# A change to a kernel

A Trainium2 kernel in raw Bass. Each change is traced through the code before it is run; then its result is given, and at the end why.

## The inputs

From the reference program:

~~~python
D_MODEL = 1024
BATCH = 1
SEQ = 512
DEPTH = 2
N_MIXERS = 2
N_A = (DEPTH + N_MIXERS - 1) // N_MIXERS
N_B = DEPTH // N_MIXERS
RWKV_HEAD = 64
RWKV_HEADS = D_MODEL // RWKV_HEAD
D_DECAY_LORA = max(32, int(round(1.8 * D_MODEL ** 0.5 / 32)) * 32)
D_AAA_LORA = max(32, int(round(1.8 * D_MODEL ** 0.5 / 32)) * 32)
D_MV_LORA = max(32, int(round(1.3 * D_MODEL ** 0.5 / 32)) * 32)
D_GATE_LORA = max(32, int(round(0.6 * D_MODEL ** 0.8 / 32)) * 32)
GN_EPS = RWKV_HEAD * 1e-5
ATT_HEADS = 16
ATT_HEAD_DIM = D_MODEL // ATT_HEADS
KV_LATENT = 128
IDX_HEADS = 8
IDX_DIM = 64
TOPK_MAX = 256
TOPK_DIV = 4
Q_BLOCK = 128
DSA_PROJ = ATT_HEADS * ATT_HEAD_DIM + KV_LATENT + IDX_HEADS * IDX_DIM + IDX_DIM + IDX_HEADS
REL_BUCKETS = 32
REL_MAX_DIST = 128
FFN_HIDDEN = -(-8 * D_MODEL // (3 * 256)) * 256
DEEPNORM_ALPHA = (2 * DEPTH) ** 0.25
DEEPNORM_BETA = (8 * DEPTH) ** -0.25
LN_EPS = 1e-5
DEPTH_2 = 1
D_CONV = D_MODEL // 2
CONV_WIDTH = 31
M_INNER = D_MODEL // 2
def setup_inputs(seed=0):
    out = dict(first_inputs(seed))
    for name, value in second_inputs(seed + 1).items():
        if name != "x":
            out[name + "_2"] = value
    return out
def setup_inputs(seed=0):
    import zlib
    import numpy as np
    out = dict(_drawn_inputs(seed))
    spreads = {}
    factors = {'rwkv_w1': 8.0,
     'rwkv_w2': 8.0,
     'rwkv_a1': 4.34,
     'rwkv_a2': 4.394,
     'rwkv_k_k': 8.0,
     'rwkv_k_a': 5.073,
     'rwkv_lnx_g': 8.0,
     'rwkv_lnx_b': 7.549,
     'dsa_kv_norm': 8.0,
     'b_ada_2': 3.035,
     'g_norm1_2': 8.0,
     'conv_dw_b_2': 8.0,
     'conv_ln_g_2': 8.0,
     'conv_ln_b_2': 8.0,
     'qk_conv_b_2': 8.0,
     'm_norm_g_2': 8.0,
     'g_norm2_2': 4.995,
     'b_rg_2': 8.0,
     'b_re_2': 7.502,
     'g_final_2': 2.756}
    for name, (base, spread) in spreads.items():
        noise = np.random.default_rng([zlib.crc32(name.encode()), seed]).standard_normal(out[name].shape)
        drawn = base * np.exp(spread * noise) if base else spread * noise
        out[name] = __import__('jax').numpy.asarray(drawn.astype(out[name].dtype))
    for name, factor in factors.items():
        out[name] = (out[name] * factor).astype(out[name].dtype)
    return out
~~~

## The kernel

This version passes the check below. Parts that the changes do not touch are left out, as marked.

~~~python
import math
from contextlib import ExitStack
import concourse.bass as bass
import numpy as np
from concourse import mybir
from concourse.alu_op_type import AluOpType as ALU
F32 = mybir.dt.float32
I32 = mybir.dt.int32
U32 = mybir.dt.uint32
F32R = mybir.dt.float32r
ACT = mybir.ActivationFunctionType
AX = mybir.AxisListType
P = 128
D = 1024
T = 512
KD = D // P
NT = T // P
HALF = 512
# ... lines 19 to 25 left out
    def link(ins):
        count[0] += 1
        ins.then_inc(sem, 1)
        engine.wait_ge(sem, count[0])
    return link
def low_half(engine, low, x, high):
    return engine.tensor_tensor(low, x, high.bitcast(F32), ALU.subtract)
def matmul_halves(nc, out, w, x, start, stop, **kw):
    nc.tensor.matmul(out, w[0], x[0], start=start, stop=False, **kw)
    nc.tensor.matmul(out, w[0], x[1], start=False, stop=False, **kw)
    return nc.tensor.matmul(out, w[1], x[0], start=False, stop=stop, **kw)
class Room:
    def __init__(self, nc, ctx, phase):
        self.nc, self.ctx, self.phase = nc, ctx, phase
        self.sems = []
        ctx.callback(self.clear)
    def sb(self, name, shape, dt=F32):
        return self.ctx.enter_context(self.nc.sbuf_tensor(f"{self.phase}_{name}", shape, dt))
    def shared(self, *tiles):
        out = []
        for name, shape, dt in tiles[:-1]:
            with self.nc.sbuf_tensor(f"{self.phase}_{name}", shape, dt) as tile:
                out.append(tile)
        return *out, self.sb(*tiles[-1])
    def ps(self, name, shape):
        return self.ctx.enter_context(self.nc.psum_tensor(f"{self.phase}_{name}", shape, F32))
    def sem(self, name):
        sem = self.nc.alloc_semaphore(f"{self.phase}_{name}")
        self.sems.append(sem)
        return sem
    def clear(self):
        if self.sems:
            self.nc.all_engine_barrier()
            self.nc.clear_and_free_semaphores(self.sems)
            self.nc.all_engine_barrier()
def by_lane(vector):
    return vector.rearrange("(p k) -> p k", k=KD)
def spread(row, n=P):
    return row.rearrange("(a d) -> a d", a=1).broadcast_to([n, row.shape[0]])
def modulation(nc, conds, weights, biases, mods, N):
    BLOCKS = N // HALF
    RING = 4
# ... lines 68 to 70 left out
        room = Room(nc, ctx, "mod")
        ring = room.sb("ring", [P, RING, N])
        acc = room.sb("acc", [P, 2, N])
        row = room.sb("row", [1, N])
# ... lines 75 to 87 left out
        stored = room.sem("stored")
# ... lines 89 to 147 left out
def swiglu(nc, phase, x_in, mod, w_in, w_out, ln_g, ln_b, ident_dram, x_out, next_cond, next_w, next_b, next_mod):
    PAIRS = NF // 2
    PIECES = NF + 2
    PIECE = 6 * D // PIECES
    shift, scale, gate = (mod[n * D:(n + 1) * D] for n in (3, 4, 5))
    with ExitStack() as ctx:
        room = Room(nc, ctx, phase)
        x, nw, x_again = room.shared(("x", [P, NT, D], F32), ("nw", [P, 2, KD, PIECE], F32), ("x_again", [P, NT, D], F32))
# ... lines 156 to 164 left out
        ident = room.sb("ident", [P, P])
        sc = room.sb("sc", [P, KD])
        sh = room.sb("sh", [P, KD])
# ... lines 168 to 180 left out
        bank = [room.ps(f"bank{i}", [P, HALF]) for i in range(8)]
# ... lines 182 to 190 left out
        row = lambda v: v.rearrange("(a n) -> a n", a=1)
# ... lines 192 to 418 left out
HEADS = 16
HD = D // HEADS
CHUNK = 64
# ... lines 422 to 424 left out
def rwkv_project(nc, room, buf, x_in, mod, w, ident_dram):
    AR, BT, KT, V, G, PC, BON = (buf[n] for n in ("AR", "BT", "KT", "V", "G", "PC", "BON"))
    shift, scale = mod[0:D], mod[D:2 * D]
    hT = room.sb("hT", [P, KD, T + 1])
    xx = room.sb("xx", [P, KD, T])
    xs_own = room.sb("xs", [P, KD, T])
    ring = room.sb("ring", [P, 2, KD * HALF])
# ... lines 432 to 434 left out
    sc = room.sb("sc", [P, KD])
    sh = room.sb("sh", [P, KD])
# ... lines 437 to 439 left out
    ident = room.sb("ident", [P, P])
# ... lines 441 to 447 left out
    W0, A0, KK, KA, RK, KA1 = range(6)
# ... lines 449 to 462 left out
    bank = [room.ps(f"bank{i}", [P, HALF]) for i in range(8)]
# ... lines 464 to 468 left out
    ring_loaded = [room.sem(f"ring_loaded{i}") for i in range(2)]
# ... lines 470 to 473 left out
    h_done = room.sem("h_done")
    xs_done = room.sem("xs_done")
    job_done = room.sem("job_done")
# ... lines 477 to 480 left out
    steps = room.sem("steps")
# ... lines 482 to 487 left out
    jobs = [("Hw", 0), ("Ha", 0)] + [(n, q) for n in ("Z", "A", "R", "K", "V") for q in range(KD)]
# ... lines 489 to 491 left out
    for name, _ in jobs:
# ... lines 493 to 736 left out
def rwkv_chunks(nc, room, buf, Y, ident_dram, masks_dram):
    AR, BT, KT, V, PC = (buf[n] for n in ("AR", "BT", "KT", "V", "PC"))
# ... lines 739 to 744 left out
    ident = room.sb("ident", [P, P])
# ... lines 746 to 753 left out
    Z = room.sb("Z", [P, D])
    U = room.sb("U", [P, D])
    S = room.sb("S", [P, 2, KD, HD])
# ... lines 757 to 785 left out
    y_psum = room.sem("y_psum")
    y_done = room.sem("y_done")
    steps = room.sem("steps")
# ... lines 789 to 1008 left out
def rwkv_finish(nc, room, buf, Y, x_in, mod, w, ln_g, ln_b, ident_dram, x_out):
    V, G, BON = buf["V"], buf["G"], buf["BON"]
    w_out = buf["AR"][:, :, :, :].rearrange("p q a t -> p q (a t)")
# ... lines 1012 to 1019 left out
    ident = room.sb("ident", [P, P])
# ... lines 1021 to 1025 left out
    bank = [room.ps(f"bank{i}", [P, HALF]) for i in range(8)]
# ... lines 1027 to 1032 left out
    steps = room.sem("steps")
# ... lines 1034 to 1038 left out
    y_psum = room.sem("y_psum")
# ... lines 1040 to 1043 left out
    normed = room.sem("normed")
    stored = room.sem("stored")
# ... lines 1046 to 1136 left out
LATENT = 128
IDX_HEADS = 8
# ... lines 1139 to 1156 left out
def dsa(nc, x_in, mod, w, ln_g, ln_b, ident_dram, buckets_dram, causal_dram, rows_dram, skew_dram, x_out):
    shift, scale, gate = (mod[n * D:(n + 1) * D] for n in range(3))
# ... lines 1159 to 1162 left out
    NK = [P * (t + 1) for t in range(NT)]
    OFF = [sum(NK[:t]) for t in range(NT)]
    SEEN = sum(NK)
    with ExitStack() as ctx:
        room = Room(nc, ctx, "dsa")
        x = room.sb("x", [P, NT, D])
        hT = room.sb("hT", [P, KD, T])
# ... lines 1170 to 1173 left out
        w_out = wq[:, :, :].rearrange("p a (k n) -> p (a k) n", n=D)
# ... lines 1175 to 1184 left out
        bias = room.sb("bias", [P, HEADS, T])
# ... lines 1186 to 1188 left out
        L = room.sb("L", [P, 2, SEEN])
# ... lines 1190 to 1193 left out
        ident = room.sb("ident", [P, P])
# ... lines 1195 to 1198 left out
        sc = room.sb("sc", [P, KD])
        sh = room.sb("sh", [P, KD])
# ... lines 1201 to 1207 left out
        bank = [room.ps(f"bank{i}", [P, HALF]) for i in range(8)]
# ... lines 1209 to 1213 left out
        ring_loaded = [room.sem(f"ring_loaded{i}") for i in range(2)]
        w_in = w["w_in"].rearrange("(p k) n -> p k n", k=KD)
        jobs = [("tok", t) for t in range(NT)] + [("kidx", 0)] + [("qidx", q) for q in range(4)] + [("q", q) for q in range(KD)]
        number = {job: n for n, job in enumerate(jobs)}
        def ring(n):
            return wq[:, n, :].rearrange("p (k n) -> p k n", k=KD)
        with nc.Block() as block:
# ... lines 1221 to 1264 left out
            def _(pe):
# ... lines 1266 to 1318 left out
                def attend(h):
# ... lines 1320 to 1324 left out
                    for ks in range(NT):
                        bk, at = ((5, 0), (6, 0), (7, 0), (6, 384))[ks]
# ... lines 1327 to 1385 left out
            def _(act):
# ... lines 1387 to 1393 left out
                def take(name, q, out, part=slice(None), scale=1.0, signal=True):
                    n = number[(name, q)]
                    act.wait_ge(s["job_done"], n + 1)
                    ins = nc.scalar.activation(out, bank[n % 4][:, part], ACT.Copy, scale=scale)
                    if signal:
                        ins.then_inc(s["act_took"], 1)
# ... lines 1400 to 1423 left out
                for h in range(HEADS + 1):
# ... lines 1425 to 1433 left out
                    if h < HEADS:
                        for t in range(NT):
                            act.wait_ge(s["max_done"], NT * h + t + 1)
                            part = L[:, h % 2, OFF[t]:OFF[t] + NK[t]]
# ... lines 1438 to 1452 left out
            def _(dve):
# ... lines 1454 to 1469 left out
                for t in range(1, NT):
                    part = sel[:, OFF[t]:OFF[t] + NK[t]]
                    for i in range(IDX_HEADS):
                        dve.wait_ge(s["relu_done"], n + 1)
                        if i == 0:
                            ins = nc.vector.tensor_scalar(part, relu[:, n % 2, 0:NK[t]], widx[:, t, 0:1], None, ALU.mult)
                        else:
                            dve.wait_ge(s["relu_used"], n)
                            ins = nc.vector.scalar_tensor_tensor(out=part, in0=relu[:, n % 2, 0:NK[t]], scalar=widx[:, t, i:i + 1], in1=part,
# ... lines 1479 to 1484 left out
                for t in range(1, NT):
                    part = sel[:, OFF[t]:OFF[t] + NK[t]]
# ... lines 1487 to 1497 left out
                for h in range(HEADS):
                    for t in range(NT):
                        part = L[:, h % 2, OFF[t]:OFF[t] + NK[t]]
# ... lines 1501 to 1503 left out
                        nc.vector.tensor_tensor(part, bank[t][:, 0:NK[t]], bias[:, h, T - NK[t]:T], ALU.add).then_inc(s["l_taken"], 1)
# ... lines 1505 to 1511 left out
                deepnorm_rows(nc, dve, link, lambda t, j: bank[2 * (t % 3) + j], s["y_psum"], x, gt, y, st, mv, rstd,
                              s["var_done"], s["root"], s["scaled"])
PT_OFF = [0, T, 2 * T, T + 384]
def by_dist_tile(L):
    return L[0:HEADS, 0, 0:SKEW]
# ... lines 1517 to 1522 stand in the diff
CQ = D_CONV // P
RMS_EPS = 1e-6
def hybrid(nc, x_in, mod, w, ident_dram, upto_dram, pick_dram, x_out):
    shift, scale, gate = (mod[n * D:(n + 1) * D] for n in range(3))
    A0, B0, Q0, V0, O0, I0, F0, GA0, GB0 = np.cumsum([0, D_CONV, D_CONV, 2 * M_INNER, M_INNER, M_INNER, M_HEADS, M_HEADS, D]).tolist()
# ... lines 1528 to 1537 stand in the diff
        qkr = qkr_flat[:, :].rearrange("p (q t) -> p q t", q=KD)
        qk = room.sb("qk", [P, KD, T])
        v = room.sb("v", [P, NT, M_HEADS, M_DIM + 1])
        o = room.sb("o", [P, NT, M_INNER])
# ... lines 1542 to 1552 stand in the diff
        vec2 = room.sb("vec2", [P, KD, QK_WIDTH + 1])
        gates = room.sb("gates", [M_HEADS, 4, T])
        bif = room.sb("bif", [M_HEADS, 2])
        cols = room.sb("cols", [P, 2, NT, M_HEADS])
        den = room.sb("den", [P, NT * M_HEADS])
        st = room.sb("st", [P, 6])
        mv = room.sb("mv", [P, NT * M_HEADS, 2])
        rstd = room.sb("rstd", [P, NT * M_HEADS])
        norm_g = room.sb("norm_g", [P, M_INNER])
        ident = room.sb("ident", [P, P])
# ... lines 1563 to 1565 left out
        sc = room.sb("sc", [P, KD])
        sh = room.sb("sh", [P, KD])
        gn = room.sb("gn", [P, KD])
        gt = room.sb("gt", [P, D])
        ssq = room.sb("ssq", [P, NT])
        rs = room.sb("rs", [P, T])
        bank = [room.ps(f"bank{i}", [P, HALF]) for i in range(8)]
# ... lines 1573 to 1594 stand in the diff
                for t in range(NT):
                    sp.dma_start(x[:, t, :], x_in[t * P:(t + 1) * P, :]).then_inc(s["x_loaded"], 16)
# ... lines 1597 to 1607 stand in the diff
                sp.wait_ge(s["qkc_done"], KD)
# ... lines 1609 to 1619 stand in the diff
                for n in range(2):
                    pool.dma_start(bif[:, n:n + 1], w["b_if"][n * M_HEADS:(n + 1) * M_HEADS].rearrange("(h a) -> h a", a=1)).then_inc(s["v_loaded"], 16)
                pool.dma_start(gt[:, :], spread(gate)).then_inc(s["v_loaded"], 16)
                pool.dma_start(norm_g[:, :], spread(w["m_norm_g"])).then_inc(s["v_loaded"], 16)
            @block.tensor
            def _(pe):
                pe.wait_ge(s["rows_loaded"], 16 * 6)
                pe.wait_ge(s["c_loaded"], 16 * 3)
                for q in range(CQ):
                    nc.tensor.transpose(bank[7][:, q * NV:(q + 1) * NV], rows1[:, q * P:(q + 1) * P], ident[0:NV, 0:NV])
                n = QK_WIDTH + 1
                for q in range(KD):
                    last = nc.tensor.transpose(bank[7][:, CQ * NV + q * n:CQ * NV + (q + 1) * n], rows2[:, q * P:(q + 1) * P], ident[0:n, 0:n])
                last.then_inc(s["vec_psum"], 1)
                pe.wait_ge(s["vec_done"], 2)
                pe.wait_ge(s["xn_done"], NT)
                for k in range(KD):
# ... lines 1637 to 1664 stand in the diff
                pe.wait_ge(s["em_done"], 1)
                pe.wait_ge(s["g_done"], 1)
                for n, row in enumerate((0, 3)):
                    for t in range(NT):
                        last = nc.tensor.transpose(bank[7][:, (n * NT + t) * M_HEADS:(n * NT + t + 1) * M_HEADS],
                                                   gates[:, row, t * P:(t + 1) * P], ident[0:M_HEADS, 0:M_HEADS])
                last.then_inc(s["cols_psum"], 1)
                pe.wait_ge(s["cv_done"], CQ)
# ... lines 1673 to 1676 left out
                pe.wait_ge(s["sq_done"], CQ)
# ... lines 1678 to 1682 left out
                pe.wait_ge(s["act_took"], EARLY - 1)
                pe.wait_ge(s["var_in"], 1)
                def numerators(h):
# ... lines 1686 to 1689 left out
                    for t in range(NT):
                        for ks in range(t + 1):
                            at = (t % 2) * (M_DIM + 1)
# ... lines 1693 to 1728 left out
                pe.wait_ge(s["hmT_done"], CQ)
                for n in range(KD):
                    pe.wait_ge(s["ya_done"], KD + n - 3)
                    for q in range(CQ):
                        last = nc.tensor.matmul(bank[n % 4][:, :], w_mout[:, q, n * P:(n + 1) * P], hmT[:, q, :], start=(q == 0), stop=(q == CQ - 1))
                    last.then_inc(s["y_psum"], 1)
                pe.wait_ge(s["ya_done"], 2 * KD)
                pe.wait_ge(s["wo_loaded"], 32)
                for t in range(NT):
                    for j in range(2):
                        for n in range(KD):
                            last = nc.tensor.matmul(bank[2 * t + j][:, :], sga[:, n, t * P:(t + 1) * P], w_out[j][:, n, :],
                                                    start=(n == 0), stop=(n == KD - 1))
                        last.then_inc(s["y_psum"], 1)
            @block.scalar
            def _(act):
                act.dma_start(pm[0:WIDTH, 0, 0:D_CONV], w["conv_dw_w"]).then_inc(s["rows_loaded"], 16)
                for n, name in enumerate(("conv_dw_b", "conv_ln_g", "conv_ln_b")):
# ... lines 1747 to 1793 stand in the diff
                    act.wait_ge(s["cen_done"], CQ + q + 1)
                    nc.scalar.activation(cv[:, q, :], cv[:, q, :], ACT.Silu, bias=vec1[:, q, WIDTH + 2:WIDTH + 3],
                                         scale=vec1[:, q, WIDTH + 1:WIDTH + 2]).then_inc(s["u_done"], 1)
                for h in range(M_HEADS):
                    for ks in range(NT):
                        n = NT * h + ks
                        act.wait_ge(s["dist_done"], n + 1)
                        part = wgt[:, n % 2, ks * P:T]
                        nc.scalar.activation(part, part, ACT.Exp, scale=-1.0).then_inc(s["w_exp"], 1)
                    for n in range(EARLY + BESIDE * h, EARLY + BESIDE * (h + 1)):
                        take(n)
                act.wait_ge(s["mvar_done"], 1)
                nc.scalar.activation(rstd[:, :], rstd[:, :], ACT.Sqrt).then_inc(s["mroot"], 1)
                act.wait_ge(s["hmT_psum"], 1)
                for q in range(CQ):
                    nc.scalar.copy(hmT[:, q, :], bank[4 + q][:, :]).then_inc(s["hmT_done"], 1)
            @block.vector
            def _(dve):
# ... lines 1812 to 1822 left out
                for t in range(NT):
                    nc.vector.tensor_scalar(xn[:, t, :], x[:, t, :], ssq[:, t:t + 1], None, ALU.mult).then_inc(s["xn_done"], 1)
                dve.wait_ge(s["v_loaded"], 16 * 7)
                dve.wait_ge(s["vec_psum"], 1)
# ... lines 1827 to 1832 stand in the diff
                                               op0=ALU.mult, op1=ALU.max).then_inc(s["abs_done"], 1)
                link(nc.vector.tensor_scalar(gates[:, 1, :], gates[:, 1, :], 0.0, None, ALU.min))
                dve.wait_ge(s["ln_done"], 1)
                link(nc.vector.tensor_tensor(gates[:, 1, :], gates[:, 1, :], gates[:, 3, :], ALU.subtract))
                link(nc.vector.memset(gates[:, 3, :], 1.0))
                link(nc.vector.tensor_tensor_scan(gates[:, 2, :], gates[:, 3, :], gates[:, 1, :], 0.0, ALU.mult, ALU.add))
                link(nc.vector.tensor_copy(gates[:, 1, :], gates[:, 2, :]))
                link(nc.vector.tensor_tensor(gates[:, 0, :], gates[:, 0, :], gates[:, 1, :], ALU.subtract))
# ... lines 1841 to 1860 stand in the diff
                        ins = nc.vector.scalar_tensor_tensor(out=qk[:, n, :], in0=qkr[:, n, j:j + T], scalar=vec2[:, n, j:j + 1], in1=qk[:, n, :],
                                                             op0=ALU.mult, op1=ALU.add)
                        if j < QK_WIDTH - 1:
# ... lines 1864 to 1869 stand in the diff
                for q in range(CQ):
                    nc.vector.scalar_tensor_tensor(out=cv[:, q, :], in0=bank[4][:, :], scalar=-1.0 / D_CONV, in1=cv[:, q, :],
                                                   op0=ALU.mult, op1=ALU.add).then_inc(s["cen_done"], 1)
                    dve.wait_ge(s["cen_done"], q + 1)
                    nc.vector.tensor_tensor(u[:, q, 0:T], cv[:, q, :], cv[:, q, :], ALU.mult).then_inc(s["sq_done"], 1)
                dve.wait_ge(s["var_psum"], 1)
                nc.vector.tensor_scalar(rs[:, :], bank[5][:, :], 1.0 / D_CONV, LN_EPS, ALU.mult, ALU.add).then_inc(s["var_in"], 1)
                dve.wait_ge(s["rs_root"], 1)
# ... lines 1878 to 1883 stand in the diff
                        i = t * M_HEADS + h
                        at = (t % 2) * (M_DIM + 1)
                        src = bank[5 + t // 2]
                        part = hm[:, t, h * M_DIM:(h + 1) * M_DIM]
                        dve.wait_ge(s["num_psum"], NT * (h + 1))
                        total = src[:, at + M_DIM:at + M_DIM + 1]
# ... lines 1890 to 1893 left out
                        nc.vector.tensor_scalar(part, src[:, at:at + M_DIM], den[:, i:i + 1], None, ALU.mult).then_inc(s["num_taken"], 1)
                        dve.wait_ge(s["num_taken"], NT * h + t + 1)
                        link(nc.vector.bn_stats(st[:, :], part))
                        link(nc.vector.bn_aggr(mv[:, i, :], st[:, :]))
                for h in range(M_HEADS):
                    dve.wait_ge(s["gb_psum"], h + 1)
                    for ks in range(NT):
                        n = NT * h + ks
                        if n >= 2:
                            dve.wait_ge(s["pm_done"], n - 1)
# ... lines 1904 to 1907 left out
                        if h >= 2 and ks == 0:
                            dve.wait_ge(s["num_psum"], NT * (h - 1))
                        part = pm[:, h % 2, KOFF[ks]:KOFF[ks] + T - ks * P]
                        b, c = score_at[ks]
# ... lines 1912 to 1917 stand in the diff
                nc.vector.tensor_scalar(rstd[:, :], mv[:, :, 1:2].rearrange("p n a -> p (n a)"), LN_EPS, None, ALU.add).then_inc(s["mvar_done"], 1)
                dve.wait_ge(s["mroot"], 1)
                link(nc.vector.reciprocal(rstd[:, :], rstd[:, :]))
                for t in range(NT):
                    for h in range(M_HEADS):
                        i = t * M_HEADS + h
                        part = hm[:, t, h * M_DIM:(h + 1) * M_DIM]
                        link(nc.vector.tensor_scalar(part, part, mv[:, i, 0:1], rstd[:, i:i + 1], ALU.subtract, ALU.mult))
                    link(nc.vector.tensor_tensor(hm[:, t, :], hm[:, t, :], norm_g[:, :], ALU.mult))
                    nc.vector.tensor_tensor(hm[:, t, :], hm[:, t, :], o[:, t, :], ALU.mult).then_inc(s["hm_done"], 1)
                for n in range(KD):
                    dve.wait_ge(s["y_psum"], n + 1)
                    nc.vector.tensor_tensor(sga[:, n, :], sga[:, n, :], bank[n % 4][:, :], ALU.mult).then_inc(s["ya_done"], 1)
                for n in range(KD):
# ... lines 1932 to 1943 stand in the diff
    return np.repeat(np.eye(M_HEADS, dtype=np.float32)[:, :, None], P, axis=2)
def upto_block():
    i = np.arange(P)
    return (i[:, None] <= i[None, :]).astype(np.float32)
GROUPS = 4
PER_GROUP = 8
EXPERTS = GROUPS * PER_GROUP
PICKS = 2
D_EXP = D // 2
EF = D_EXP // P
ROUTES = GROUPS + EXPERTS
UNITS = T * PICKS // P + EXPERTS + 2
# ... lines 1956 to 1961 left out
def descending():
    row = np.concatenate([8 - np.arange(PER_GROUP), 4 - np.arange(GROUPS), np.arange(UNITS)])
    return np.repeat(row[None].astype(np.float32), P, axis=0)
def moe(nc, x_in, mod, w, ident_dram, earlier_dram, numbers_dram, desc_dram, h_dram, table_dram, ys_dram, out):
    with ExitStack() as ctx:
# ... lines 1967 to 1970 left out
        raw, low = {}, {}
# ... lines 1972 to 1984 left out
def route(nc, room, x_in, mod, w, ident_dram, earlier_dram, numbers_dram, desc_dram, h_dram, table_dram, ys_dram,
          weight, slot, units, raw, loaded, w_views):
    shift, scale = mod[3 * D:4 * D], mod[4 * D:5 * D]
    x = room.sb("x", [P, NT, D])
    h = room.sb("h", [P, NT, D])
    hT = room.sb("hT", [P, KD, T])
# ... lines 1991 to 1993 left out
    add = room.sb("add", [P, D])
    gn = room.sb("gn", [P, D])
    ssq = room.sb("ssq", [P, NT])
    ident = room.sb("ident", [P, P])
    earlier = room.sb("earlier", [P, P])
# ... lines 1999 to 2019 left out
    blocks = room.sb("blocks", [P, EXPERTS])
# ... lines 2021 to 2023 left out
    before = room.sb("before", [1, UNITS, EXPERTS])
    u_exp = room.sb("u_exp", [1, 3, UNITS])
    bank = [room.ps(f"bank{i}", [P, HALF]) for i in range(8)]
# ... lines 2027 to 2187 left out
    high = {"g": room.sb("g_high", [P, KD, D_EXP], F32R), "u": room.sb("u_high", [P, KD, D_EXP], F32R), "d": room.sb("d_high", [P, EF, D], F32R)}
# ... lines 2189 to 2198 left out
    ident = room.sb("ident", [P, P])
# ... lines 2200 to 2209 left out
    stored = [room.sem(f"stored{i}") for i in range(2)]
# ... lines 2211 to 2302 left out
            def take_high(name, i, h):
                act.wait_ge(loaded[name][h], i * 16 + 16)
                nc.scalar.copy(flat(high[name][:, :, :]), flat(raw[name][h][:, :, :])).then_inc(s[f"{name}_high"], 1)
# ... lines 2306 to 2448 left out
    ident = a["ident"]
# ... lines 2450 to 2478 left out
    arrays.update(ident=np.eye(P, dtype=np.float32), masks=chunk_masks(), buckets=distance_buckets(), causal=causal_block(),
                  upto=upto_block(), picks=head_picks(), earlier=earlier_block(), numbers=token_numbers(), desc=descending())
# ... lines 2481 to 2487 left out
~~~

## The check

Each version is built for the chip and then run in the instruction-level simulator with its race detector on. The run must end, and the outputs must be finite and agree with the reference within bounds. A version can fail by a data race, a semaphore race, a deadlock, NaN or inf, wrong values, a read of memory that it has not written, or a refusal by the build. The simulator fills memory that was never written with NaN and refuses most reads of bytes that still belong to an earlier tile. The race detector takes semaphore waits and drains, with what follows from them, as order. Queue order serves between TensorE's matmuls and transposes, except in the row-tile case below; on another engine it does not order a compute instruction's write after an earlier compute instruction's read, whatever the distance. It also counts as data races, when nothing orders them, two engines on one PSUM bank and 32-partition quadrant, reads included; two matmuls from different row tiles of one tiling mode into one bank and quadrant; and two Pool instructions in which different Q7 cores both read or both write the same 16 partitions, the cores being counted from each operand's start partition. A wait on an engine's compute instruction covers its earlier compute instructions. Most reads of SBUF or PSUM bytes last written under another tensor's name are refused, padding included.

## Change 1, to the kernel above

~~~diff
--- before.py
+++ after.py
@@ -1517,6 +1517,8 @@
 D_CONV = D // 2
 WIDTH = 31
 QK_WIDTH = 4
+WB = 256
+F_ROW = 32
 M_HEADS = 4
 M_INNER = D // 2
 M_DIM = M_INNER // M_HEADS
@@ -1528,10 +1530,13 @@
     NV = WIDTH + 3
     with ExitStack() as ctx:
         room = Room(nc, ctx, "hyb")
-        x = room.sb("x", [P, NT, D])
-        hT = room.sb("hT", [P, KD, T])
+        x, hT_high, x_again = room.shared(("x", [P, NT, D], F32), ("hT_high", [P, KD, T], F32R), ("x_again", [P, NT, D], F32))
+        hT, hT_low, w_out0 = room.shared(("hT", [P, KD, T], F32), ("hT_low", [P, KD, T], F32R), ("w_out0", [P, KD, HALF], F32))
+        with ExitStack() as ring_ctx:
+            ring = Room(nc, ring_ctx, "hyb")
+            raw_low = [ring.shared((f"wb{i}", [P, KD, WB], F32), (f"wb_low{i}", [P, KD, WB], F32R)) for i in range(2)]
+            wb_high = [ring.sb(f"wb_high{i}", [P, KD, WB], F32R) for i in range(2)]
         wr = room.sb("wr", [P, 2, KD * HALF])
-        w_if = room.sb("w_if", [P, KD, 2 * M_HEADS])
         u = room.sb("u", [P, CQ, WIDTH - 1 + T])
         cv = room.sb("cv", [P, CQ, T])
         qkr_flat = room.sb("qkr", [P, KD * (QK_WIDTH - 1 + T)])
@@ -1542,11 +1547,12 @@
         sga = room.sb("sga", [P, KD, T])
         sgb = room.sb("sgb", [P, KD, T])
         xn = sgb[:, :, :].rearrange("p (t a) n -> p t (a n)", t=NT)
-        hm = room.sb("hm", [P, NT, M_INNER])
+        *third, hm = room.shared(("wb2", [P, KD, WB], F32), ("wb_low2", [P, KD, WB], F32R), ("hm", [P, NT, M_INNER], F32))
+        wb, wb_low = zip(*raw_low, third)
         hmT = u[:, :, 0:T]
-        wgt = room.sb("wgt", [P, 2, T])
+        w_if, w_if_low, wgt = room.shared(("w_if", [P, KD, P], F32), ("w_if_low", [P, KD, P], F32R), ("wgt", [P, 2, T], F32))
         KOFF = [ks * T - P * (ks * (ks - 1) // 2) for ks in range(NT)]
-        pm = room.sb("pm", [P, 2, KOFF[3] + P])
+        w_if_high, pm = room.shared(("w_if_high", [P, KD, P], F32R), ("pm", [P, 2, KOFF[3] + P], F32))
         rows1 = pm[0:NV, 0, 0:D_CONV]
         rows2 = pm[0:QK_WIDTH + 1, 1, 0:2 * M_INNER]
         vec1 = room.sb("vec1", [P, CQ, NV])
@@ -1573,22 +1579,28 @@
         names = """rows_loaded x_loaded c_loaded v_loaded if_loaded wc_loaded wm_loaded wo_loaded ssq_done root xn_done vec_psum vec_done xT_psum h_done
                    job_done act_took glu_done qkc_done qk_done cv_done mean_psum cen_done sq_done var_psum var_in rs_root u_done
                    if_psum if_taken abs_done exp_done ln_done g_done m_done em_done cols_psum cols_done gb_psum s_psum dist_done w_exp
-                   pm_done num_psum num_taken mvar_done mroot hm_done hmT_psum hmT_done y_psum ya_done steps psteps normed stored"""
+                   pm_done num_psum num_taken mvar_done mroot hm_done hmT_psum hmT_done y_psum ya_done steps psteps normed stored
+                   if_zeroed if_high if_split h_split wb_highs wb_split x_again_loaded"""
         s = {n: room.sem(n) for n in names.split()}
-        ring_loaded = [room.sem(f"ring_loaded{i}") for i in range(2)]
+        wb_loaded = [room.sem(f"wb_loaded{i}") for i in range(3)]
         w_in = w["w_in"].rearrange("(p k) n -> p k n", k=KD)
-        blocks = [("b", B0), ("a", A0), ("q", Q0), ("k", Q0 + HALF), ("v", V0), ("o", O0),
-                  ("ga", GA0), ("ga", GA0 + HALF), ("gb", GB0), ("gb", GB0 + HALF)]
-        jobs = [(n, q) for n in range(len(blocks)) for q in range(4)]
-        EARLY = 28
+        parts = [("b", B0, 2), ("a", A0, 2), ("q", Q0, 2), ("k", Q0 + HALF, 2), ("v", V0, 2), ("o", O0, 2), ("ga", GA0, 4), ("gb", GB0, 4)]
+        blocks = [(name, c0 + i * WB, i) for name, c0, n in parts for i in range(n)]
+        jobs = [(n, q) for n, (name, _, _) in enumerate(blocks) for q in range(NT if name in "vo" else 2)]
+        jobs_through = [sum(blk <= n for blk, _ in jobs) for n in range(len(blocks))]
+        LATE = 4
+        EARLY = len(jobs) - 2 * LATE
         BESIDE = (len(jobs) - EARLY) // M_HEADS
         job_bank = [n % 4 if n < EARLY else (3, 7)[n % 2] for n in range(len(jobs))]
+        wb_at = [n % 3 for n in range(len(blocks) - LATE)] + [1, 0, 1, 0]
         score_at = [(0, 0), (1, 0), (2, 0), (1, T - P)]
-        def ring(n):
-            return wr[:, n % 2, :].rearrange("p (k n) -> p k n", k=KD)
+        def loads_of(n):
+            return sum(at == wb_at[n] for at in wb_at[:n + 1])
+        def before_in_buffer(n):
+            return max((m for m in range(n) if wb_at[m] == wb_at[n]), default=None)
         w_conv = wr[:, 0, :].rearrange("p (q n) -> p q n", q=CQ)
         w_mout = wr[:, 1, :].rearrange("p (q n) -> p q n", q=CQ)
-        w_out = [hT[:, :, :], qkr_flat[:, 0:KD * HALF].rearrange("p (q n) -> p q n", q=KD)]
+        w_out = [w_out0[:, :, :], qkr_flat[:, 0:KD * HALF].rearrange("p (q n) -> p q n", q=KD)]
         with nc.Block() as block:
             @block.sync
             def _(sp):
@@ -1597,11 +1609,14 @@
                 sp.dma_start(ident[:, :], ident_dram).then_inc(s["c_loaded"], 16)
                 sp.dma_start(upto[:, :], upto_dram).then_inc(s["c_loaded"], 16)
                 sp.dma_start(pick[:, :, :], pick_dram).then_inc(s["c_loaded"], 16)
-                sp.dma_start(w_if[:, :, :], w_in[:, :, I0:I0 + 2 * M_HEADS]).then_inc(s["if_loaded"], 16)
-                for n, (_, c0) in enumerate(blocks):
-                    if n >= 2:
-                        sp.wait_ge(s["job_done"], 4 * (n - 1))
-                    sp.dma_start(ring(n), w_in[:, :, c0:c0 + HALF]).then_inc(ring_loaded[n % 2], 16)
+                sp.wait_ge(s["if_zeroed"], 1)
+                for row, c0 in ((0, I0), (F_ROW, F0)):
+                    sp.dma_start(w_if[:, :, row:row + M_HEADS], w_in[:, :, c0:c0 + M_HEADS]).then_inc(s["if_loaded"], 16)
+                for n, (_, c0, _) in enumerate(blocks):
+                    m = before_in_buffer(n)
+                    if m is not None:
+                        sp.wait_ge(s["job_done"], jobs_through[m])
+                    sp.dma_start(wb[wb_at[n]][:, :, :], w_in[:, :, c0:c0 + WB]).then_inc(wb_loaded[wb_at[n]], 16)
                 sp.wait_ge(s["job_done"], len(jobs))
                 sp.dma_start(w_conv, w["w_conv_out"].rearrange("(q p) n -> p q n", p=P)).then_inc(s["wc_loaded"], 16)
                 sp.dma_start(w_mout, w["w_m_out"].rearrange("(q p) n -> p q n", p=P)).then_inc(s["wm_loaded"], 16)
@@ -1609,11 +1624,14 @@
                 for j in range(2):
                     sp.dma_start(w_out[j], w["w_out"].rearrange("(q p) n -> p q n", p=P)[:, :, j * HALF:(j + 1) * HALF]).then_inc(s["wo_loaded"], 16)
                 for t in range(NT):
+                    sp.dma_start(x_again[:, t, :], x_in[t * P:(t + 1) * P, :]).then_inc(s["x_again_loaded"], 16)
+                for t in range(NT):
                     sp.wait_ge(s["normed"], 2 * t + 2)
-                    sp.dma_start(x_out[t * P:(t + 1) * P, :], x[:, t, :]).then_inc(s["stored"], 16)
+                    sp.dma_start(x_out[t * P:(t + 1) * P, :], x_again[:, t, :]).then_inc(s["stored"], 16)
                 sp.wait_ge(s["stored"], 16 * NT)
             @block.gpsimd
             def _(pool):
+                nc.gpsimd.memset(w_if[:, :, :], 0.0).then_inc(s["if_zeroed"], 1)
                 pool.dma_start(sc[:, :], by_lane(scale)).then_inc(s["v_loaded"], 16)
                 pool.dma_start(sh[:, :], by_lane(shift)).then_inc(s["v_loaded"], 16)
                 pool.dma_start(gn[:, :], by_lane(w["g_norm"])).then_inc(s["v_loaded"], 16)
@@ -1637,28 +1655,30 @@
                     for t in range(NT):
                         last = nc.tensor.transpose(bank[k][:, t * P:(t + 1) * P], xn[:, t, k:D:KD], ident[:, :])
                     last.then_inc(s["xT_psum"], 1)
-                pe.wait_ge(s["h_done"], KD)
-                pe.wait_ge(s["if_loaded"], 16)
-                for n in range(2):
-                    for k in range(KD):
-                        last = nc.tensor.matmul(bank[4 + n][0:M_HEADS, :], w_if[:, k, n * M_HEADS:(n + 1) * M_HEADS], hT[:, k, :],
-                                                start=(k == 0), stop=(k == KD - 1))
-                    last.then_inc(s["if_psum"], 1)
+                pe.wait_ge(s["if_split"], 1)
+                for k in range(KD):
+                    pe.wait_ge(s["h_split"], k + 1)
+                    last = matmul_halves(nc, bank[4][:, :], (w_if_high[:, k, :], w_if_low[:, k, :]), (hT_high[:, k, :], hT_low[:, k, :]),
+                                         start=(k == 0), stop=(k == KD - 1))
+                last.then_inc(s["if_psum"], 1)
                 def project(n):
                     blk, q = jobs[n]
                     name = blocks[blk][0]
-                    pe.wait_ge(ring_loaded[blk % 2], 16 * (blk // 2 + 1))
+                    pe.wait_ge(s["wb_split"], blk + 1)
                     if n == EARLY + 1:
                         pe.wait_ge(s["cols_done"], 1)
                     elif n == EARLY:
                         pe.wait_ge(s["act_took"], n)
                     elif n >= 4:
                         pe.wait_ge(s["act_took"], n - (3 if n < EARLY else 1))
+                    high, low = wb_high[blk % 2], wb_low[wb_at[blk]]
+                    cols = slice(q * P, (q + 1) * P)
                     for k in range(KD):
-                        lhs, rhs = ring(blk)[:, k, q * P:(q + 1) * P], hT[:, k, :]
                         if name in "vo":
-                            lhs, rhs = hT[:, k, q * P:(q + 1) * P], ring(blk)[:, k, :]
-                        last = nc.tensor.matmul(bank[job_bank[n]][:, :], lhs, rhs, start=(k == 0), stop=(k == KD - 1))
+                            out, left, right = bank[job_bank[n]][:, 0:WB], (hT_high[:, k, cols], hT_low[:, k, cols]), (high[:, k, :], low[:, k, :])
+                        else:
+                            out, left, right = bank[job_bank[n]][:, :], (high[:, k, cols], low[:, k, cols]), (hT_high[:, k, :], hT_low[:, k, :])
+                        last = matmul_halves(nc, out, left, right, start=(k == 0), stop=(k == KD - 1))
                     last.then_inc(s["job_done"], 1)
                 for n in range(EARLY - 2):
                     project(n)
@@ -1747,47 +1767,60 @@
                     act.dma_start(pm[WIDTH + n:WIDTH + n + 1, 0, 0:D_CONV], w[name].rearrange("(a n) -> a n", a=1)).then_inc(s["rows_loaded"], 16)
                 act.dma_start(pm[0:QK_WIDTH, 1, 0:2 * M_INNER], w["qk_conv_w"]).then_inc(s["rows_loaded"], 16)
                 act.dma_start(pm[QK_WIDTH:QK_WIDTH + 1, 1, 0:2 * M_INNER], w["qk_conv_b"].rearrange("(a n) -> a n", a=1)).then_inc(s["rows_loaded"], 16)
+                def take_high(n):
+                    act.wait_ge(wb_loaded[wb_at[n]], 16 * loads_of(n))
+                    nc.scalar.copy(wb_high[n % 2][:, :, :], wb[wb_at[n]][:, :, :]).then_inc(s["wb_highs"], 1)
                 act.wait_ge(s["ssq_done"], NT)
                 nc.scalar.activation(ssq[:, :], ssq[:, :], ACT.Sqrt).then_inc(s["root"], 1)
                 act.wait_ge(s["vec_done"], 2)
+                act.wait_ge(s["if_loaded"], 32)
+                nc.scalar.copy(w_if_high[:, :, :], w_if[:, :, :]).then_inc(s["if_high"], 1)
                 for k in range(KD):
                     act.wait_ge(s["xT_psum"], k + 1)
                     nc.scalar.activation(hT[:, k, :], bank[k][:, :], ACT.Identity, bias=sh[:, k:k + 1], scale=sc[:, k:k + 1]).then_inc(s["h_done"], 1)
                 for n in range(2):
-                    act.wait_ge(s["if_psum"], n + 1)
-                    nc.scalar.activation(gates[:, n, :], bank[4 + n][0:M_HEADS, :], ACT.Identity, bias=bif[:, n:n + 1]).then_inc(s["if_taken"], 1)
+                    take_high(n)
+                act.wait_ge(s["if_psum"], 1)
+                for n, row in enumerate((0, F_ROW)):
+                    nc.scalar.activation(gates[:, n, :], bank[4][row:row + M_HEADS, :], ACT.Identity, bias=bif[:, n:n + 1]).then_inc(s["if_taken"], 1)
                 act.wait_ge(s["abs_done"], 1)
                 nc.scalar.activation(gates[:, 3, :], gates[:, 3, :], ACT.Exp, scale=-1.0).then_inc(s["exp_done"], 1)
                 act.wait_ge(s["exp_done"], 1)
                 nc.scalar.activation(gates[:, 3, :], gates[:, 3, :], ACT.Ln, bias=1.0).then_inc(s["ln_done"], 1)
                 def take(n):
                     blk, q = jobs[n]
-                    name = blocks[blk][0]
+                    name, _, part = blocks[blk]
+                    at = 2 * part + q
+                    own = slice(part * WB, (part + 1) * WB)
                     src = bank[job_bank[n]]
                     act.wait_ge(s["job_done"], n + 1)
                     if name == "b":
-                        ins = nc.scalar.activation(cv[:, q, :], src[:, :], ACT.Sigmoid)
+                        ins = nc.scalar.activation(cv[:, at, :], src[:, :], ACT.Sigmoid)
                     elif name == "a":
-                        ins = nc.scalar.copy(u[:, q, WIDTH - 1:], src[:, :])
+                        ins = nc.scalar.copy(u[:, at, WIDTH - 1:], src[:, :])
                     elif name in "qk":
-                        ins = nc.scalar.copy(qkr[:, (0 if name == "q" else 4) + q, QK_WIDTH - 1:], src[:, :])
+                        ins = nc.scalar.copy(qkr[:, (0 if name == "q" else 4) + at, QK_WIDTH - 1:], src[:, :])
                     elif name == "v":
-                        ins = nc.scalar.copy(v[:, q, :, 0:M_DIM], src[:, :].rearrange("p (h i) -> p h i", h=M_HEADS))
+                        heads = slice(part * WB // M_DIM, (part + 1) * WB // M_DIM)
+                        ins = nc.scalar.copy(v[:, q, heads, 0:M_DIM], src[:, 0:WB].rearrange("p (h i) -> p h i", i=M_DIM))
                     elif name == "o":
-                        ins = nc.scalar.activation(o[:, q, :], src[:, :], ACT.Sigmoid)
+                        ins = nc.scalar.activation(o[:, q, own], src[:, 0:WB], ACT.Sigmoid)
                     else:
-                        ins = nc.scalar.activation((sga if name == "ga" else sgb)[:, (blk % 2) * 4 + q, :], src[:, :], ACT.Sigmoid)
+                        ins = nc.scalar.activation((sga if name == "ga" else sgb)[:, at, :], src[:, :], ACT.Sigmoid)
                     ins.then_inc(s["act_took"], 1)
+                    if n + 1 == jobs_through[blk] and blk + 2 < len(blocks):
+                        take_high(blk + 2)
                 for n in range(4):
                     take(n)
                 act.wait_ge(s["m_done"], 1)
                 nc.scalar.activation(gates[:, 3, :], gates[:, 3, :], ACT.Exp, scale=-1.0).then_inc(s["em_done"], 1)
-                for n in range(4, EARLY - 1):
+                for n in range(4, EARLY - 6):
                     take(n)
                 for n in range(KD):
                     act.wait_ge(s["qkc_done"], n + 1)
                     nc.scalar.activation(qk[:, n, :], qk[:, n, :], ACT.Silu).then_inc(s["qk_done"], 1)
-                take(EARLY - 1)
+                for n in range(EARLY - 6, EARLY):
+                    take(n)
                 act.wait_ge(s["var_in"], 1)
                 nc.scalar.activation(rs[:, :], rs[:, :], ACT.Sqrt).then_inc(s["rs_root"], 1)
                 for q in range(CQ):
@@ -1827,6 +1860,17 @@
                 link(nc.vector.tensor_copy(vec1[:, :, :].rearrange("p q n -> p (q n)"), bank[7][:, 0:CQ * NV]))
                 nc.vector.tensor_copy(vec2[:, :, :].rearrange("p q n -> p (q n)"), bank[7][:, CQ * NV:CQ * NV + KD * (QK_WIDTH + 1)]).then_inc(s["vec_done"], 1)
                 nc.vector.scalar_tensor_tensor(out=sc[:, :], in0=sc[:, :], scalar=1.0, in1=gn[:, :], op0=ALU.add, op1=ALU.mult).then_inc(s["vec_done"], 1)
+                def low(n):
+                    dve.wait_ge(s["wb_highs"], n + 1)
+                    low_half(nc.vector, wb_low[wb_at[n]][:, :, :], wb[wb_at[n]][:, :, :], wb_high[n % 2][:, :, :]).then_inc(s["wb_split"], 1)
+                dve.wait_ge(s["if_high"], 1)
+                low_half(nc.vector, w_if_low[:, :, :], w_if[:, :, :], w_if_high[:, :, :]).then_inc(s["if_split"], 1)
+                for k in range(KD):
+                    dve.wait_ge(s["h_done"], k + 1)
+                    link(nc.vector.tensor_copy(hT_high[:, k, :], hT[:, k, :]))
+                    low_half(nc.vector, hT_low[:, k, :], hT[:, k, :], hT_high[:, k, :]).then_inc(s["h_split"], 1)
+                low(0)
+                low(1)
                 dve.wait_ge(s["vec_done"], 2)
                 dve.wait_ge(s["if_taken"], 2)
                 nc.vector.scalar_tensor_tensor(out=gates[:, 3, :], in0=gates[:, 1, :], scalar=-1.0, in1=gates[:, 1, :],
@@ -1841,20 +1885,23 @@
                 nc.vector.tensor_tensor_scan(gates[:, 2, :], gates[:, 0, :], gates[:, 0, :], 0.0, ALU.max, ALU.max).then_inc(s["g_done"], 1)
                 dve.wait_ge(s["g_done"], 1)
                 nc.vector.tensor_tensor(gates[:, 3, :], gates[:, 1, :], gates[:, 2, :], ALU.add).then_inc(s["m_done"], 1)
-                for q in range(CQ):
+                low(2)
+                def glu(q):
                     dve.wait_ge(s["act_took"], 4 + q + 1)
                     nc.vector.tensor_tensor(u[:, q, WIDTH - 1:], u[:, q, WIDTH - 1:], cv[:, q, :], ALU.mult).then_inc(s["glu_done"], 1)
-                for q in range(CQ):
                     dve.wait_ge(s["glu_done"], q + 1)
-                    link(nc.vector.tensor_scalar(cv[:, q, :], u[:, q, 0:T], vec1[:, q, 0:1], vec1[:, q, WIDTH:WIDTH + 1], ALU.mult, ALU.add))
-                    for j in range(1, WIDTH):
+                def taps(q, j0, j1):
+                    for j in range(j0, j1):
+                        if j == 0:
+                            link(nc.vector.tensor_scalar(cv[:, q, :], u[:, q, 0:T], vec1[:, q, 0:1], vec1[:, q, WIDTH:WIDTH + 1], ALU.mult, ALU.add))
+                            continue
                         ins = nc.vector.scalar_tensor_tensor(out=cv[:, q, :], in0=u[:, q, j:j + T], scalar=vec1[:, q, j:j + 1], in1=cv[:, q, :],
                                                              op0=ALU.mult, op1=ALU.add)
                         if j < WIDTH - 1:
                             link(ins)
                         else:
                             ins.then_inc(s["cv_done"], 1)
-                for n in range(KD):
+                def qk_taps(n):
                     dve.wait_ge(s["act_took"], 8 + n + 1)
                     link(nc.vector.tensor_scalar(qk[:, n, :], qkr[:, n, 0:T], vec2[:, n, 0:1], vec2[:, n, QK_WIDTH:QK_WIDTH + 1], ALU.mult, ALU.add))
                     for j in range(1, QK_WIDTH):
@@ -1864,6 +1911,43 @@
                             link(ins)
                         else:
                             ins.then_inc(s["qkc_done"], 1)
+                low(3)
+                glu(0)
+                taps(0, 0, 9)
+                low(4)
+                glu(1)
+                taps(0, 9, 20)
+                low(5)
+                glu(2)
+                glu(3)
+                taps(0, 20, WIDTH)
+                low(6)
+                taps(1, 0, 11)
+                low(7)
+                taps(1, 11, 22)
+                low(8)
+                taps(1, 22, WIDTH)
+                low(9)
+                for n in range(3):
+                    qk_taps(n)
+                low(10)
+                for n in range(3, 6):
+                    qk_taps(n)
+                low(11)
+                for n in range(6, KD):
+                    qk_taps(n)
+                taps(2, 0, 4)
+                low(12)
+                taps(2, 4, 15)
+                low(13)
+                taps(2, 15, 26)
+                low(14)
+                taps(2, 26, WIDTH)
+                taps(3, 0, 6)
+                low(15)
+                taps(3, 6, 17)
+                low(16)
+                taps(3, 17, WIDTH)
                 dve.wait_ge(s["cols_psum"], 1)
                 nc.vector.tensor_copy(cols[:, :, :, :].rearrange("p a t h -> p (a t h)"), bank[7][:, 0:2 * NT * M_HEADS]).then_inc(s["cols_done"], 1)
                 dve.wait_ge(s["mean_psum"], 1)
@@ -1878,6 +1962,7 @@
                 link(nc.vector.reciprocal(rs[:, :], rs[:, :]))
                 for q in range(CQ):
                     nc.vector.tensor_tensor(cv[:, q, :], cv[:, q, :], rs[:, :], ALU.mult).then_inc(s["cen_done"], 1)
+                low(17)
                 dve.wait_ge(s["cols_done"], 1)
                 def normalise(h):
                     for t in range(NT):
@@ -1912,6 +1997,8 @@
                         link(nc.vector.scalar_tensor_tensor(out=part, in0=bank[b][:, c:c + T - ks * P], scalar=M_DIM ** -0.5, in1=wgt[:, n % 2, ks * P:T],
                                                             op0=ALU.mult, op1=ALU.mult))
                         nc.vector.tensor_tensor(part[:, 0:P], part[:, 0:P], upto[:, :], ALU.mult).then_inc(s["pm_done"], 1)
+                    if h < 2:
+                        low(18 + h)
                     if h:
                         normalise(h - 1)
                 normalise(M_HEADS - 1)
@@ -1932,12 +2019,13 @@
                     dve.wait_ge(s["y_psum"], KD + n + 1)
                     link(nc.vector.tensor_tensor(sgb[:, n, :], sgb[:, n, :], bank[n % 4][:, :], ALU.mult))
                     nc.vector.tensor_tensor(sga[:, n, :], sga[:, n, :], sgb[:, n, :], ALU.add).then_inc(s["ya_done"], 1)
+                dve.wait_ge(s["x_again_loaded"], 16 * NT)
                 for t in range(NT):
                     for j in range(2):
                         c = slice(j * HALF, (j + 1) * HALF)
                         dve.wait_ge(s["y_psum"], 2 * KD + 2 * t + j + 1)
                         link(nc.vector.tensor_tensor(xn_row(sgb, t, c), bank[2 * t + j][:, :], gt[:, c], ALU.mult))
-                        nc.vector.tensor_tensor(x[:, t, c], x[:, t, c], xn_row(sgb, t, c), ALU.add).then_inc(s["normed"], 1)
+                        nc.vector.tensor_tensor(x_again[:, t, c], x_again[:, t, c], xn_row(sgb, t, c), ALU.add).then_inc(s["normed"], 1)
 def xn_row(buf, t, c):
     return buf[:, :, :].rearrange("p (t a) n -> p t (a n)", t=NT)[:, t, c]
 def head_picks():
~~~

### Trace

1. Hunks in order.
- Constants: adds `WB = 256`, `F_ROW = 32`.
- Allocation: `x`/`hT_high`/`x_again` share 16 KiB, as do `hT`/`hT_low`/`w_out0`. `wb0`, `wb1`, `wb_high0` and `wb_high1` lie where `wr` is placed.
- `wb2`/`wb_low2` lie under `hm`, `w_if`/`w_if_low` under `wgt`, `w_if_high` under `pm`.
- Semaphores and jobs: seven new names, `wb_loaded[3]`, 20 blocks, job tables, `wb_at`.
- sync: two `w_if` loads behind `if_zeroed`, block loads behind `jobs_through`, `x_again` loads and stores.
- gpsimd: memset of `w_if`.
- tensor: the gate matmuls go into `bank[4]` alone, waits change from `h_done` to `h_split`, and projections are split in halves.
- scalar: `take_high`, `w_if_high`, gate reads at partitions 0 and 32, new `take` indices and order.
- vector: `low(n)`, the split of `hT`, `glu`/`taps`/`qk_taps` interleaved, `low(17..19)`, and a final add on `x_again`.

2. Space. `wb0`, `wb1`, `wb_high0` and `wb_high1` are 8*256*4 = 8192 bytes each, together 32768. `wr` is 2*4096*4 = 32768, so it covers them exactly. `hm` is 4*512*4 = 8192, equal to `wb2`. `wgt` is 4096, equal to `w_if`. `pm` is 2*1280*4 = 10240, larger than `w_if_high` at 4096. No total grows.

3. Does `w_if_high` destroy `rows1`? It covers `pm[:, 0, 0:1024]`, and `rows1` is in `pm[0:34, 0, 0:512]`. The ACT copy stands after `act.wait_ge(s["vec_done"], 2)`. The first `vec_done` increment comes from a DVE copy that follows `vec_psum`, hence after every transpose of the rows. `rows2` starts at byte 5120, outside it. The overlap is harmless.

4. Does `hT_high` overwrite `x` too early? The DVE write waits `h_done >= k + 1`. ACT got there through `xT_psum`, and PE through `pe.wait_ge(s["xn_done"], NT)`. All DVE reads of `x` for `xn` are therefore ordered before it by waits, without relying on queue order.

5. The split of `hT`, k=0: ACT writes `hT[:,0]`, DVE waits `h_done >= 1`, copies to `hT_high[:,0]` through `link`, then writes `hT_low[:,0]` over `hT[:,0]`. The link orders the copy's read before that write. PE reads both only after `h_split >= 1`. The operand bytes are sound for k=3 and k=7 as well.

6. What about the PSUM bank those matmuls write? Before them PE runs, for k = 0..7, `nc.tensor.transpose(bank[k][:, t * P:(t + 1) * P], xn[:, t, k:D:KD], ident[:, :])`. So `bank[4]` holds the transposed columns for k=4. Their reader is ACT's fifth activation: `nc.scalar.activation(hT[:, k, :], bank[k][:, :], ...)`, which brings `h_done` to 5.
The old code had `pe.wait_ge(s["h_done"], KD)` before writing banks 4 and 5. The diff removes that line. In its place stand `pe.wait_ge(s["if_split"], 1)` and, inside the loop, `pe.wait_ge(s["h_split"], k + 1)`.

7. Does `if_split` cover ACT's read? Its chain is the DVE subtract, after `dve.wait_ge(s["if_high"], 1)`, after ACT's copy of `w_if`. That copy is before the whole activation loop on ACT, so `if_split` implies nothing about any `h_done`.
Does `h_split >= 1` cover it? The first increment follows `dve.wait_ge(s["h_done"], 1)`, which implies only the read of `bank[0]`. At k=0 PE issues `matmul_halves(nc, bank[4][:, :], ..., start=True)`, writing 128 partitions x 512 columns of bank 4. ACT's read of bank 4 is four activations later than what was waited for.
Only at k=4, where PE waits `h_split >= 5`, is that read known to be finished. By then PE has issued 12 matmuls into the bank (k = 0..3, three each).

8. Could another wait hide it? ACT has no wait between its k=0 and k=4 activations except `xT_psum`, already incremented by PE before the matmuls. ACT's later `if_psum` wait stands after the loop. Nothing in either direction orders the read with the k=0 write. These are two engines on one bank and all four quadrants; the Trainium skill's PSUM page calls that access a collision that the hardware does not arbitrate. A matmul that lands first would also make `hT[:, 4, :]` wrong, but the missing order is present on every schedule.

9. Remaining places: the gate rows. `w_if` is memset on Pool, `if_zeroed` gates the DMAs, and ACT waits `if_loaded >= 32`, both loads of 16. Columns 0..3 and 32..35 yield PSUM partitions 0..3 and 32..35, read as `bank[4][row:row + M_HEADS, :]`. Every column of `w_if` is initialised.

10. Job counts: b, a, q, k give 16; v and o give 16; ga and gb give 16; total 48. `EARLY` is 40 and `BESIDE` 2. `wb_at` for blocks 14..19 is 2, 0, 1, 0, 1, 0. Block 17 waits `job_done >= 40` (block 15), block 18 waits 42, block 19 waits 44. Each reload of a buffer follows the finished job of its former tenant.

11. High buffers: `take_high(n + 2)` runs after ACT has seen the last job of block n, which itself followed `wb_split >= n + 1`. So DVE's read of `wb_high[n % 2]` and PE's reads are both over.

12. Deadlock at the interleaving? `low(3)` needs `take_high(3)`, made in `take(3)` before the `m_done` wait. `low(14)` needs `take_high(14)`, made in `take(33)`; job 33 needs `low(12)`, earlier on DVE. `low(15)` needs `take(35)`, after the Silus, whose `qkc_done` reaches 8 before `low(12)`. `low(17)` needs `take(39)`, before the `var_in` wait. The printed order advances; part of the PE order around the late jobs is left out.

13. The ending: `x_again` loads follow `job_done >= 48`, so `hT_high` is no longer read. DVE waits all four loads before adding. `w_out0` follows the same wait.

14. Weighing. Memory reuse in SBUF is well guarded. The one failure is the lost order between ACT's read of `bank[4]` for k=4 and PE's first gate matmul into that bank. It needs no special schedule and is met at the start of this phase, so the forecast is a reported data race. Wrong values would be only its consequence.

Verdict before the run: it fails with a data race (chance of passing: 4 in 100).

### Result

The version failed with a data race.

~~~text
PsumBankConflict: PSUM bank conflict (core 0): Activation READ(hyb_bank4) and the earlier PE WRITE(hyb_bank4) both use PSUM bank 4, partitions 0-31, and nothing orders them: the earlier instruction is PE instruction #6698 and engine Activation is only synchronized with PE instructions through #6683.
Prior Instruction I-10359 :  PE Matmult out=[dt.float32@hyb_bank4_set:[[512, 128], [1, 512]]] in=[dt.float32r@hyb_hT_high_set:[[4096, 128], [1, 512]], dt.float32r@hyb_w_if_low_set:[[1024, 128], [1, 128]]] start_tensor_calc=False stop_tensor_calc=False tile_size=(128, 128) tile_position=(0, 0) 
Current Instruction I-11939 : ACT Activation wait:S[hyb_xT_psum]>=5 out=[dt.float32@hyb_hT_set+2048:[[4096, 128], [1, 512]]] in=[dt.float32@hyb_bank4_set:[[512, 128], [1, 512]], dt.float32@hyb_sh_set+4:[[8, 128], [1, 1]], dt.float32@hyb_sc_set+4:[[8, 128], [1, 1]], 0] func=ActivationFunctionType.Identity  update:S[hyb_h_done]++1
~~~

## Trying a fix

Steps 6 to 8 already found this: the Activation read of hyb_bank4 behind hyb_xT_psum >= 5 is unordered against the PE Matmult that reads hyb_hT_high and hyb_w_if_low. The repair can supply the fifth h_done before that bank's first matmul; the removed KD wait does.

~~~diff
--- before.py
+++ after.py
@@ -1656,4 +1656,5 @@
                         last = nc.tensor.transpose(bank[k][:, t * P:(t + 1) * P], xn[:, t, k:D:KD], ident[:, :])
                     last.then_inc(s["xT_psum"], 1)
+                pe.wait_ge(s["h_done"], KD)
                 pe.wait_ge(s["if_split"], 1)
                 for k in range(KD):
~~~

With h_done at KD, every Activation read of the transposed columns is over before PE writes bank 4. Those eight activations need only xT_psum, which PE has already raised, so the wait adds no cycle and no space. The projections into banks 0 to 3 come later and are covered too. The remaining risk is a second fault hidden by this early stop, chiefly in the left-out PE order around the late jobs or in the accuracy of the halves. Chance of passing: 88 in 100.

The patched version passed the check.

The run confirms that the added wait orders the `bank[4]` read and that no second fault stops the check; the patched version was not run on a chip. The eight activations need more than `xT_psum`: on ACT they also stand behind the waits for `ssq_done`, `vec_done` and `if_loaded`. None of these needs a PE instruction after the added wait, so there is still no cycle. The wait cures the fault but orders more than needed: `h_done >= 5` would cover `bank[4]`, while `KD` also holds the gate matmuls for k = 0..4 until the last three activations are done. It gives up that overlap and keeps the rest of the change.

## Why change 1 failed

The deciding rule, from the check and the Trainium skill's PSUM page, is that two engines on one bank and quadrant need an order made by waits or drains, reads included. Before the change `pe.wait_ge(s["h_done"], KD)` gave it for all eight banks at once. A chip could be harmed: the hardware does not arbitrate, and the `start=True` matmul can overwrite the transposed data before ACT reads it.

The trace in hindsight. The forecast was right, by the right cause. Steps 6 and 7 decided it: the removed `h_done` wait, and `h_split >= 1` covering only `bank[0]`. Step 12 left part of the late PE order open because those lines are left out; the patched version, which differs only in one added PE wait, shows that the interleaving does not deadlock and that the shared SBUF tiles pass the check. No second fault was named.

To carry over. When a wait for all of a stage is split into one wait per iteration, check it also against the PSUM banks the next writer reuses: the first iteration's wait, or one before it, must cover the other engines' last accesses to the bank it writes, besides its own operands.
